# Fox attention: the per-head pipeline of query/key projection, row maxima and score loop is rescheduled uniformly for all heads

A Trainium2 kernel in Tile, reviewed for correctness before it was run.

## The reference

~~~python
import math
import jax, jax.numpy as jnp
from jax import lax
import numpy as np
D_MODEL = 1024
BATCH = 1
SEQ = 1024
DEPTH = 1
SSM_GROUP = 16
SSM_GROUPS = D_MODEL // 32
SSM_WIDTH = SSM_GROUP * SSM_GROUPS
SSM_STATE = 64
DT_MIN = 1e-3
DT_MAX = 1e-1
FOX_HEAD_DIM = 64
FOX_HEADS = D_MODEL // 128
FOX_WIDTH = FOX_HEADS * FOX_HEAD_DIM
Q_BLOCK = 128
MEM_LEN = 256
MEM_HEADS = 4
MEM_HEAD_DIM = 128
MEM_WIDTH = MEM_HEADS * MEM_HEAD_DIM
FFN_HIDDEN = -(-8 * D_MODEL // (3 * 256)) * 256
N_BRANCHES = 2
RMS_EPS = 1e-6
SPLIT_Q = SSM_WIDTH
SPLIT_K = SPLIT_Q + FOX_WIDTH
SPLIT_V = SPLIT_K + FOX_WIDTH
SPLIT_F = SPLIT_V + FOX_WIDTH
SPLIT_G = SPLIT_F + FOX_HEADS
IN_WIDTH = SPLIT_G + N_BRANCHES * D_MODEL
kernel_name = "hybrid_s5_fox_gated_block"
def rms_norm(x, gain):
    xf = x.astype(jnp.float32)
    y = xf * lax.rsqrt(jnp.mean(xf * xf, axis=-1, keepdims=True) + RMS_EPS)
    return (y * gain.astype(jnp.float32)).astype(x.dtype)
def _linear_recurrence_op(left, right):
    a1, b1 = left
    a2, b2 = right
    return a1 * a2, a2 * b1 + b2
def s5_ssm(u, lam_re, lam_im, log_dt, b_re, b_im, c_re, c_im, d_skip):
    bsz, seq, _ = u.shape
    f32 = jnp.float32
    uf = u.astype(f32).reshape(bsz, seq, SSM_GROUPS, SSM_GROUP)
    lam = lax.complex(lam_re.astype(f32), lam_im.astype(f32))
    dt = jnp.exp(log_dt.astype(f32))[:, None]
    lam_bar = jnp.exp(lam * dt)
    b = lax.complex(b_re.astype(f32), b_im.astype(f32))
    b_bar = ((lam_bar - 1.0) / lam)[..., None] * b
    c = lax.complex(c_re.astype(f32), c_im.astype(f32))
    bu = jnp.einsum('gpn,blgn->blgp', b_bar, uf.astype(jnp.complex64))
    a = jnp.broadcast_to(lam_bar, bu.shape)
    _, states = lax.associative_scan(_linear_recurrence_op, (a, bu), axis=1)
    y = jnp.einsum('gnp,blgp->blgn', c, states).real
    y = y + d_skip.astype(f32).reshape(SSM_GROUPS, SSM_GROUP) * uf
    return y.reshape(bsz, seq, SSM_WIDTH).astype(u.dtype)
def forgetting_attention(q, k, v, f_logit):
    bsz, seq, n_heads, head_dim = q.shape
    log_f = jax.nn.log_sigmoid(f_logit.astype(jnp.float32))
    cum = jnp.cumsum(log_f, axis=1).transpose(0, 2, 1)
    kh = k.transpose(0, 2, 1, 3)
    vh = v.transpose(0, 2, 1, 3)
    n_blocks = seq // Q_BLOCK
    q_blocks = q.transpose(0, 2, 1, 3).reshape(bsz, n_heads, n_blocks, Q_BLOCK, head_dim).transpose(2, 0, 1, 3, 4)
    c_blocks = cum.reshape(bsz, n_heads, n_blocks, Q_BLOCK).transpose(2, 0, 1, 3)
    starts = jnp.arange(n_blocks, dtype=jnp.int32) * Q_BLOCK
    key_pos = jnp.arange(seq, dtype=jnp.int32)
    scale = head_dim ** -0.5
    def one_block(args):
        qb, cb, start = args
        s = jnp.einsum('bhqd,bhkd->bhqk', qb, kh).astype(jnp.float32) * scale
        s = s + cb[..., :, None] - cum[..., None, :]
        q_pos = start + jnp.arange(Q_BLOCK, dtype=jnp.int32)
        causal = key_pos[None, :] <= q_pos[:, None]
        s = jnp.where(causal, s, -jnp.inf)
        p = jax.nn.softmax(s, axis=-1)
        return jnp.einsum('bhqk,bhkd->bhqd', p.astype(vh.dtype), vh)
    out = lax.map(one_block, (q_blocks, c_blocks, starts))
    return out.transpose(1, 0, 3, 2, 4).reshape(bsz, seq, n_heads * head_dim)
def memory_cross_attention(n, m, w_q, w_kv, w_o):
    bsz, seq, _ = n.shape
    mem_len = m.shape[1]
    q = (n @ w_q).reshape(bsz, seq, MEM_HEADS, MEM_HEAD_DIM)
    k, v = jnp.split(m @ w_kv, 2, axis=-1)
    k = k.reshape(bsz, mem_len, MEM_HEADS, MEM_HEAD_DIM)
    v = v.reshape(bsz, mem_len, MEM_HEADS, MEM_HEAD_DIM)
    s = jnp.einsum('blhd,bmhd->bhlm', q, k).astype(jnp.float32) * (MEM_HEAD_DIM ** -0.5)
    p = jax.nn.softmax(s, axis=-1)
    o = jnp.einsum('bhlm,bmhd->blhd', p.astype(v.dtype), v).reshape(bsz, seq, MEM_WIDTH)
    return o @ w_o
def setup_inputs(seed: int = 0) -> dict:
    key = jax.random.key(seed)
    ks = jax.random.split(key, 32)
    f32 = jnp.float32
    L = DEPTH
    def nrm(k, shape, fan_in):
        return jax.random.normal(k, shape, f32) * (fan_in ** -0.5)
    def gain(k, shape):
        return 1.0 + 0.01 * jax.random.normal(k, shape, f32)
    n_idx = jnp.arange(SSM_STATE, dtype=f32)
    lam_re = -0.5 + 0.01 * jax.random.normal(ks[4], (L, SSM_GROUPS, SSM_STATE), f32)
    lam_im = math.pi * n_idx + 0.01 * jax.random.normal(ks[5], (L, SSM_GROUPS, SSM_STATE), f32)
    log_dt = jax.random.uniform(ks[6], (L, SSM_GROUPS), f32, math.log(DT_MIN), math.log(DT_MAX))
    return {
        "x": jax.random.normal(ks[0], (BATCH, SEQ, D_MODEL), f32),
        "mem": jax.random.normal(ks[1], (BATCH, MEM_LEN, D_MODEL), f32),
        "norm_mix": gain(ks[2], (L, D_MODEL)),
        "w_in": nrm(ks[3], (L, D_MODEL, IN_WIDTH), D_MODEL),
        "b_forget": jax.random.uniform(ks[7], (L, FOX_HEADS), f32, 1.0, 5.0),
        "lam_re": lam_re,
        "lam_im": lam_im,
        "log_dt": log_dt,
        "b_re": nrm(ks[8], (L, SSM_GROUPS, SSM_STATE, SSM_GROUP), 2 * SSM_GROUP),
        "b_im": nrm(ks[9], (L, SSM_GROUPS, SSM_STATE, SSM_GROUP), 2 * SSM_GROUP),
        "c_re": nrm(ks[10], (L, SSM_GROUPS, SSM_GROUP, SSM_STATE), SSM_STATE),
        "c_im": nrm(ks[11], (L, SSM_GROUPS, SSM_GROUP, SSM_STATE), SSM_STATE),
        "d_skip": jax.random.normal(ks[12], (L, SSM_WIDTH), f32),
        "w_glu": nrm(ks[13], (L, SSM_WIDTH, 2 * D_MODEL), SSM_WIDTH),
        "w_fox_o": nrm(ks[14], (L, FOX_WIDTH, D_MODEL), FOX_WIDTH),
        "w_mix_out": nrm(ks[15], (L, D_MODEL, D_MODEL), D_MODEL),
        "norm_mem_q": gain(ks[16], (L, D_MODEL)),
        "norm_mem_kv": gain(ks[17], (L, D_MODEL)),
        "w_mem_q": nrm(ks[18], (L, D_MODEL, MEM_WIDTH), D_MODEL),
        "w_mem_kv": nrm(ks[19], (L, D_MODEL, 2 * MEM_WIDTH), D_MODEL),
        "w_mem_o": nrm(ks[20], (L, MEM_WIDTH, D_MODEL), MEM_WIDTH),
        "norm_ffn": gain(ks[21], (L, D_MODEL)),
        "w_ffn_in": nrm(ks[22], (L, D_MODEL, 2 * FFN_HIDDEN), D_MODEL),
        "w_ffn_out": nrm(ks[23], (L, FFN_HIDDEN, D_MODEL), FFN_HIDDEN),
        "norm_final": gain(ks[24], (D_MODEL,)),
    }
def reference(x, mem, norm_mix, w_in, b_forget, lam_re, lam_im, log_dt, b_re, b_im, c_re, c_im,
              d_skip, w_glu, w_fox_o, w_mix_out, norm_mem_q, norm_mem_kv, w_mem_q, w_mem_kv,
              w_mem_o, norm_ffn, w_ffn_in, w_ffn_out, norm_final):
    bsz, seq, _ = x.shape
    h = x
    for l in range(DEPTH):
        u = rms_norm(h, norm_mix[l])
        proj = u @ w_in[l]
        u_ssm, q, k, v, f_logit, gate_logits = jnp.split(
            proj, [SPLIT_Q, SPLIT_K, SPLIT_V, SPLIT_F, SPLIT_G], axis=-1)
        y_ssm = jax.nn.gelu(s5_ssm(u_ssm, lam_re[l], lam_im[l], log_dt[l], b_re[l], b_im[l],
                                   c_re[l], c_im[l], d_skip[l]))
        glu_a, glu_b = jnp.split(y_ssm @ w_glu[l], 2, axis=-1)
        out_a = glu_a * jax.nn.sigmoid(glu_b)
        att = forgetting_attention(
            q.reshape(bsz, seq, FOX_HEADS, FOX_HEAD_DIM),
            k.reshape(bsz, seq, FOX_HEADS, FOX_HEAD_DIM),
            v.reshape(bsz, seq, FOX_HEADS, FOX_HEAD_DIM),
            f_logit + b_forget[l])
        out_b = att @ w_fox_o[l]
        gate_a, gate_b = jnp.split(jax.nn.sigmoid(gate_logits), 2, axis=-1)
        h = h + (gate_a * out_a + gate_b * out_b) @ w_mix_out[l]
        h = h + memory_cross_attention(rms_norm(h, norm_mem_q[l]), rms_norm(mem, norm_mem_kv[l]),
                                       w_mem_q[l], w_mem_kv[l], w_mem_o[l])
        f_a, f_b = jnp.split(rms_norm(h, norm_ffn[l]) @ w_ffn_in[l], 2, axis=-1)
        h = h + (jax.nn.silu(f_a) * f_b) @ w_ffn_out[l]
    return rms_norm(h, norm_final)
_drawn_inputs = setup_inputs
def setup_inputs(seed=0):
    import zlib
    import numpy as np
    out = dict(_drawn_inputs(seed))
    spreads = {}
    factors = {'norm_mix': 8.0,
     'lam_re': 8.0,
     'lam_im': 3.051,
     'log_dt': 3.111,
     'b_re': 4.258,
     'b_im': 4.321,
     'c_re': 4.341,
     'c_im': 4.284,
     'norm_mem_q': 8.0,
     'norm_mem_kv': 8.0,
     'norm_ffn': 7.681,
     'norm_final': 5.708}
    for name, (base, spread) in spreads.items():
        noise = np.random.default_rng([zlib.crc32(name.encode()), seed]).standard_normal(out[name].shape)
        drawn = base * np.exp(spread * noise) if base else spread * noise
        out[name] = __import__('jax').numpy.asarray(drawn.astype(out[name].dtype))
    for name, factor in factors.items():
        out[name] = (out[name] * factor).astype(out[name].dtype)
    return out
~~~

## The kernel before

This version passed the check below.

Parts that the change does not touch are left out, as marked.

~~~python
from collections import namedtuple
from contextlib import ExitStack, contextmanager, nullcontext
import concourse.bass as bass
import concourse.tile as tile
from concourse import mybir
from concourse.masks import make_identity
from concourse._compat import with_exitstack
F32 = mybir.dt.float32
F32R = mybir.dt.float32r
I32 = mybir.dt.int32
BF16 = mybir.dt.bfloat16
POOL = mybir.EngineType.Pool
AF = mybir.ActivationFunctionType
ALU = mybir.AluOpType
AX = mybir.AxisListType
PSUM = bass.MemoryType.PSUM
DRAM = bass.MemoryType.DRAM
P = 128
D = 1024
L = 1024
NT = 8
GRP = 32
NH = 8
DH = 64
ML = 256
MH = 4
FH = 2816
EPS = 1e-6
SLOT = 1040
RAW = 1072
WSLOT = 1088
NEG = -1.0e30
PSLOT = (0, 0, 1, 2, 3, 3, 4, 5, 5, 6, 7, 8, 9, 10, 10, 11)
RSLOT = (1, 2, 2, 3, 4, 4, 5, 6, 7, 7, 8, 8)
RSLOT_LATE = (0, 1, 2, 3, 4, 4, 5, 5, 6, 6, 7, 7)
ORDER_IN = """
X60 Fn Fm G0 F1 D2 F0 G1 D3 F2 D0 Qn F3 An Qm Bn Cn Am Sn Bm Q1 Cm Tn1 Sm Tn0 En10 En00 en10 Tm1 W2 en00 Em10 w2
Tm0 Q0 em10 Em00 A0 B0 em00 C0 W3 K2 S1 Q2 w3 T10 D4 S0 k2 T11 F6 W0 K3 j2 E110 w0 E111 Q3 D1 e110 e111 D5 E100 A1
K0 F5 B1 E101 e100 k3 e101 C1 W4 S2 Q6 w4 T00 T21 k0 T01 E000 D7 S3 W1 V0 e000 E010 w1 E011 E001 W5 D6 e001 e010
K1 F4 E210 e011 D8 E211 w5 Q5 F7 D9 Y1 e210 W7 e211 j3 T20 j0 k1 w7 V1 E200 E201 W6 e200 e201 Db j1 Da w6 Q4 T31
T30 A2 E310 B2 V2 E311 e310 E300 e311 E301 C2 W8 S5 e300 V3 e301 Q7 S4 w8 T40 v0 T41 E400 y0 T51 E401 U00 W9 e400
e401 A3 B3 C3 E510 w9 E511 v1 E410 Wb e510 e511 y1 T50 Z2 S6 E411 U10 E500 Z0 E501 wb Wa L0 Y0 e500 e501 wa S7 T60
U30 E600 e410 E601 e411 e600 e601 u10 u00 T70 u30 T71 E700 T61 E701 e700 U20 E710 e701 E610 e710 E711 L1 E611 e711
e610 e611 u20 U01 U11 u01 O0 o0 U21 u11 O1 o1 U31 u21 u31
"""
C_U, C_Q, C_K, C_V, C_G = 0, 512, 1024, 1536, 2056
MAGIC = 12582912.0
RSQRT_BITS = 1597463007.0
INV_LN2 = 1.4426950408889634
LN2_HI = 0.693359375
LN2_LO = -2.12194440e-4
INV_2PI = 0.15915494309189535
TWO_PI_1 = 6.28125
TWO_PI_2 = 1.934051513671875e-3
TWO_PI_3 = 6.283185307179586 - TWO_PI_1 - TWO_PI_2
EXP_C = [1.0 / 5040, 1.0 / 720, 1.0 / 120, 1.0 / 24, 1.0 / 6, 0.5, 1.0]
SIN_C = [1.0 / 6227020800, -1.0 / 39916800, 1.0 / 362880, -1.0 / 5040, 1.0 / 120, -1.0 / 6]
COS_C = [1.0 / 479001600, -1.0 / 3628800, 1.0 / 40320, -1.0 / 720, 1.0 / 24, -0.5]
def f32(ap):
    return ap.bitcast(F32)
class Act:
    def __init__(self, pool, tag, bufs, nk, n, kg=2, name="a"):
        self.kg, self.width = kg, D // kg
        def mk(s):
            return [[pool.tile([P, D], F32R, tag=tag, bufs=bufs, name=f"{name}{s}{k}_{h}")
                     .rearrange("p (k c) -> p k c", k=kg)
                     for h in range(n // self.width)] for k in range(nk // kg)]
        self.hi, self.lo = mk("h"), mk("l")
    def rhs(self, k, h):
        return tuple(t[k // self.kg][h][:, k % self.kg, :] for t in (self.hi, self.lo))
    def tok(self, k, t, nk=1):
        h, o = divmod(t * P, self.width)
        i = k % self.kg
        return tuple(a[k // self.kg][h][:, i:i + nk, o:o + P] if nk > 1 else a[k // self.kg][h][:, i, o:o + P]
                     for a in (self.hi, self.lo))
def weave(main, side, lead=0):
    n, m, done = len(main) - lead, len(side), 0
    for i, f in enumerate(main):
        f()
        want = m if i + 1 == len(main) else max(0, (i + 1 - lead) * m // max(n, 1))
        while done < want:
            side[done]()
            done += 1
class Shared:
    def __init__(self, pool):
        self.pool = pool
    def tmp(self, name, dt=F32):
        return self.pool.tile([P, D], dt, tag="tmp", bufs=5, name=name)
    def half(self, name, dt=F32):
        return self.pool.tile([P, 512], dt, tag="half", bufs=8, name=name)
class Block:
    BANKS = {"mm": 3, "sc": 2, "pv": 2, "misc": 1}
    def __init__(self, ctx, tc):
        self.tc, self.nc = tc, tc.nc
        nc = self.nc
        self.V, self.A, self.G, self.T, self.S = nc.vector, nc.scalar, nc.gpsimd, nc.tensor, nc.sync
        self.const = ctx.enter_context(tc.tile_pool(name="const", bufs=1))
        self.small = ctx.enter_context(tc.tile_pool(name="small", bufs=3))
        self.wpool = ctx.enter_context(tc.tile_pool(name="wpool", bufs=4))
        self.dram = ctx.enter_context(tc.tile_pool(name="dram", bufs=1, space=DRAM))
        self.psum = ctx.enter_context(tc.tile_pool(name="psum", bufs=2, space=PSUM))
        self.ident = self.const.tile([P, P], F32, name="ident")
        make_identity(nc, self.ident)
        self.mhalf = self.const.tile([P, 2], F32, name="mhalf")
        nc.vector.memset(self.mhalf, -0.5)
        self.junk = self.const.tile([P, 512], BF16, name="junk")
        self.nbank = 0
        self.chain = {}
    def bank(self, tag=None):
        if tag is None:
            self.nbank = (self.nbank + 1) % 5
            tag = ("mm", "sc", "mm", "sc", "mm")[self.nbank]
        return self.psum.tile([P, 512], F32, tag=tag, bufs=self.BANKS[tag], name=tag)
    @contextmanager
    def in_order(self, but=()):
# ... lines 116 to 121 left out
        for i in traced[n:]:
            if i.engine in but:
                continue
            if i.engine in self.chain:
                self.tc.add_manual_dep(i, self.chain[i.engine], mybir.DependencyInfo(
# ... lines 127 to 130 left out
    def wload(self, pieces, cols, pool_lo=False, behind=None):
        raw = self.wpool.tile([P, RAW], F32, tag="raw", bufs=2, name="raw")
# ... lines 133 to 135 left out
        hi = self.wpool.tile([P, WSLOT], F32R, tag="whi", name="whi")
        lo = self.wpool.tile([P, WSLOT], F32R, tag="wlo", name="wlo")
# ... lines 138 to 144 left out
    def mm3(self, ps, lh, ll, rh, rl, first, last):
        T = self.T
# ... lines 147 to 156 left out
    def rstd(self, src):
        ss = self.small.tile([P, 2], F32, name="ss")
        for i in range(2):
            self.A.activation(self.junk, src[:, 512 * i:512 * i + 512], AF.Square, scale=1.0 / 32, accum_out=ss[:, i:i + 1])
        return self.rsqrt(ss, parts=2)
    def rsqrt(self, ms, pool=True, parts=1):
        V, n = self.V, ms.shape[-1] // parts
        v, ri, t = [self.small.tile([P, n], dt, name=f"{s}{n}") for s, dt in (("ms", F32), ("r0", I32), ("rt", F32))]
        r = f32(ri)
        if parts == 2:
            V.tensor_scalar(out=v, in0=ms[:, 0:1], scalar1=ms[:, 1:2], scalar2=EPS, op0=ALU.add, op1=ALU.add)
        else:
# ... lines 169 to 178 left out
    def bcast_gain(self, pool, g):
        gb = pool.tile([P, D], F32, tag="gbc", bufs=1, name="gbc")
# ... lines 181 to 205 left out
    def exp_parts(self, tile_, X):
        V = self.V
# ... lines 208 to 219 left out
    def sincos(self, pool, X, n, tag):
        V = self.V
        def tl(s):
            if s in ("k", "h2"):
                return pool.tile([P, 256], F32, tag="craw", bufs=2, name=f"{tag}_{s}")[:, :n]
            return pool.tile([P, n], F32, tag=f"{tag}_{s}", bufs=1, name=f"{tag}_{s}")
# ... lines 226 to 247 left out
def hybrid_block_kernel(ctx: ExitStack, tc: tile.TileContext, x, mem, norm_mix, w_in, b_forget,
# ... lines 249 to 251 left out
    B = Block(ctx, tc)
# ... lines 253 to 258 left out
    u_d = B.dram.tile([4, 8, P, P], F32, name="u_d")
    y_d = B.dram.tile([4, 2, 8, P, P], F32, name="y_d")
    gate_d = B.dram.tile([2 * D, L], F32, name="gate_d")
    att_d = B.dram.tile([2, NH * DH, L], F32, name="att_d")
    cum_d = B.dram.tile([NH, 2, L], F32, name="cum_d")
    rd_d = B.dram.tile([NH, L], F32, name="rd_d")
    kv_d = B.dram.tile([4, P, D], F32, name="kv_d")
    mt_d = B.dram.tile([8, 4, P, 512], F32, name="mt_d")
    big = ctx.enter_context(tc.tile_pool(name="big", bufs=16))
    uT = Act(big, "big", 16, 8, L, name="u")
    with tc.tile_pool(name="ssm", bufs=1) as sp:
        s5 = S5(B, sp, lam_re[0], lam_im[0], log_dt[0], b_re[0], b_im[0], c_re[0], c_im[0], d_skip[0])
        with tc.tile_pool(name="xin", bufs=1) as xp:
            gates = Gates(B, w_in)
            prepared = stage_in(B, xp, s5, gates, x, mem, norm_mix[0], norm_mem_kv[0], w_in, w_mem_kv, uT, u_d, kv_d)
        with tc.tile_pool(name="qp", bufs=1, reuse_waits="tile") as qp:
# ... lines 275 to 277 left out
    sh = Shared(ctx.enter_context(tc.tile_pool(name="sh", bufs=1, reuse_waits="tile")))
    wg_d = B.dram.tile([4, P, 2 * D], F32, name="wg_d")
    glu = Glu(B, sh, yT, wg_d, gate_d)
    with tc.tile_pool(name="fox", bufs=1, reuse_waits="tile") as fp:
        Fox(B, fp, sh, uT, w_in, b_forget[0], cum_d, rd_d, att_d).run(y_d, yT, aT, w_glu, wg_d,
                                                                       [f for j in range(4) for f in glu.values(j)])
    with tc.tile_pool(name="st2", bufs=1, reuse_waits="tile") as s2:
        stage_tail(B, big, s2, sh, x, glu, aT, gate_d, kv_d, mt_d, w_fox_o, w_mix_out, norm_mem_q[0], w_mem_q,
                   w_mem_o, norm_ffn[0], w_ffn_in, w_ffn_out, norm_final, out)
def stage_in(B, xp, s5, gates, x, mem, g_mix, g_kv, w_in, w_mem_kv, uT, u_d, kv_d):
    V, A, T, S, small = B.V, B.A, B.T, B.S, B.small
    junk = xp.tile([P, D], BF16, name="junk")
# ... lines 290 to 292 left out
    def xtile(name="xt"):
        return xp.tile([P, D], F32, tag="xt", bufs=12, name=name)
# ... lines 295 to 300 left out
    def square(t):
        i = t if t < 0 else t // 2
        if i not in ss:
            ss[i] = small.tile([P, 1 if t < 0 else 2], F32, name="ss1" if t < 0 else "ss2", bufs=2 if t < 0 else 4)
        c = 0 if t < 0 else t % 2
        A.activation(junk, tiles[t], AF.Square, scale=1.0 / 32, accum_out=ss[i][:, c:c + 1])
    def root_start(i):
        n = 1 if i < 0 else 2
        v, ri, t_ = [small.tile([P, n], dt, name=f"{s}{n}") for s, dt in (("ms", F32), ("r0", I32), ("rt", F32))]
# ... lines 310 to 334 left out
    def wget(i):
# ... lines 336 to 343 left out
        elif i % 3 == 2:
            raw[i] = xp.tile([P, D], F32, tag="xraw", bufs=1, name="xraw")
        else:
            raw[i] = B.wpool.tile([P, RAW], F32, tag="raw", bufs=2, name="raw")[:, :D]
# ... lines 348 to 355 left out
    def whi(i):
        hi["w", i] = [B.wpool.tile([P, WSLOT], F32R, tag=t_, name=t_)[:, :D] for t_ in ("whi", "wlo")]
# ... lines 358 to 366 left out
    def half(kind, i):
        if not kv:
            kv.extend(xp.tile([P, D], F32R, tag="kv", bufs=4, name="kv") for _ in range(4))
# ... lines 370 to 391 left out
    def ssm_out(q, h):
        if h == 0:
            hi["u", q] = xp.tile([P, D], F32, tag="kv", bufs=4, name="us")
# ... lines 395 to 416 left out
class Gates:
    def __init__(self, B, w_in):
        self.B, self.w_in, self.raw, self.w = B, w_in, {}, {}
    def load(self, p, n):
        raw = self.raw[p, n] = self.B.wpool.tile([P, RAW], F32, tag="raw", bufs=2, name="raw")[:, :D]
        src = self.w_in[4 * n * P:4 * (n + 1) * P, C_G + 256 * p:C_G + 256 * (p + 1)]
        self.B.S.dma_start(raw.rearrange("p (k c) -> p k c", k=4), src.rearrange("(k p) c -> p k c", p=P))
    def hi(self, p, n):
        self.w[p, n] = [self.B.wpool.tile([P, WSLOT], F32R, tag=t_, name=t_)[:, :D] for t_ in ("whi", "wlo")]
# ... lines 426 to 431 left out
class MixSums:
    def __init__(self, B, pool, w, t_d):
        self.B, self.pool, self.w, self.t_d, self.rows = B, pool, w, t_d, {}
    def fetch(self, p, i):
        t_ = self.rows[p, i] = self.pool.tile([P, D], F32, tag="wo", bufs=3, name="wo")
# ... lines 437 to 443 left out
def stage_ssm(B, s5, qp, gates, prepared, mixed, uT, gate_d, u_d, y_d):
    A = B.A
# ... lines 446 to 457 left out
    def gate(j, h):
# ... lines 459 to 461 left out
        gs = qp.tile([P, 512], F32, tag="gs", bufs=2, name="gs")
        A.activation(gs, ps, AF.Sigmoid)
        A.dma_start(gate_d[j * P:(j + 1) * P, 512 * h:512 * h + 512], gs)
    for q in range(4):
# ... lines 466 to 479 left out
        at(b + 6, lambda q=q: s5.store(q, y_d))
    for p, (i0, i1, i2) in enumerate(((22, 23, 25), (24, 26, 27), (26, 28, 29), (28, 30, 31))):
        at(i0, lambda p=p: mixed.fetch(p, 0))
        at(i1, lambda p=p: mixed.fetch(p, 1))
# ... lines 484 to 504 left out
def stage_tail(B, big, s2, sh, x, glu, aT, gate_d, kv_d, mt_d, w_fox_o, w_mix_out, g_mq, w_mem_q, w_mem_o, g_ffn,
# ... lines 506 to 508 left out
    def bslot(dt=F32, name="b"):
        return big.tile([P, D], dt, tag="big", name=name)
    def slot(dt=F32, name="t"):
        return s2.tile([P, D], dt, tag="t", bufs=NS2, name=name)
# ... lines 513 to 531 left out
    mc_d = B.dram.tile([8, 4, P, 512], F32, name="mc_d")
# ... lines 533 to 552 left out
    AHEAD_IN = 2
    w_d = B.dram.tile([AHEAD_IN, 7, P, D], F32, name="w_d")
    pre = {}
    def ahead(j):
# ... lines 557 to 566 left out
        def plain():
            hl, _ = pair(0)
            B.split(*hl, pre[j][0])
            for i, t_ in enumerate(hl):
                keep(i, t_)
        def sums():
# ... lines 573 to 581 left out
            B.split(*w6, ra[:, :512])
            for i, t_ in enumerate(hl):
                keep(2 + i, t_)
        def seventh():
# ... lines 586 to 588 left out
        def rest():
# ... lines 590 to 592 left out
            B.split(*w4, ra[:, 512:])
            for i, t_ in enumerate(hl):
                keep(5 + i, t_)
        return [fetch, plain, sums, seventh, rest]
# ... lines 597 to 605 left out
    def product_set(sets, ops, seq, np_):
        def mm(m, i):
# ... lines 608 to 610 left out
            gi = slice(i * P, (i + 1) * P)
            for k, (l_, r_) in enumerate(((lh, rh), (lh, rl), (ll, rh))):
                T.matmul(ps, l_[:, gi], r_, start=n in (1, 2, 7) and p == 0 and k == 0,
                         stop=p == np_ - 1 and k == 2, skip_group_check=True)
        return mm
    TERMS = {1: (0, 0, ALU.add), 2: (0, 0, ALU.add), 6: (4, 0, ALU.add), 7: (4, 1, ALU.subtract),
# ... lines 617 to 623 left out
    def m_get(m):
# ... lines 625 to 631 left out
        if own:
            r_ = sh.half("or")
            S.dma_start(r_, src)
            t_ = B.wpool.tile([P, WSLOT], F32R, tag=("whi", "wlo")[m % 2], name="wb")[:, :D]
# ... lines 636 to 658 left out
    MLAST, MAHEAD = 3, 5
    weave([lambda j=j: glu_steps(j) for j in range(8)], [f for j in range(AHEAD_IN) for f in ahead(j)])
    fox_part(5)
    a_sums(mixed.pop(4), mixed.pop(5), 512, mc_d, 2, kept)
# ... lines 663 to 670 left out
    gcol = small.tile([P, 8], F32, name="gcol", bufs=1)
    grow = small.tile([8, P], F32, name="grow", bufs=1)
# ... lines 673 to 679 left out
    def norm(t):
        if t % 4 == 0:
            u2[t // 4] = Act(s2, "t", NS2, 8, 512, name=f"u2{t // 4}")
        xs = s2.tile([P, D], F32, tag="xs", bufs=1, name="xs")
# ... lines 684 to 689 left out
    def mq_weights(h):
        raw = B.wpool.tile([P, RAW], F32, tag="raw", bufs=2, name="raw")[:, :D]
# ... lines 692 to 694 left out
        hl = [B.wpool.tile([P, WSLOT], F32R, tag=t_, name=t_)[:, :D] for t_ in ("whi", "wlo")]
# ... lines 696 to 703 left out
    wq = []
    for m, (n, p) in enumerate(mseq):
        if n == 3 and p > 3 - MLAST:
            break
# ... lines 708 to 711 left out
        if n in (7, 5, 4) and p % 2 == 0 and len(wq) < MH:
            wq.append(mq_weights(len(wq)))
        if p == 3:
            for i in range(4):
# ... lines 716 to 723 left out
    def mem_q(h, hf):
        ps = B.bank()
        B.gemm_t(ps, *wq[h], u2[hf], 0, 8)
        B.split(*qT.rhs(h, hf), ps)
    weave([lambda h=h: mem_q(h, 0) for h in range(MH)], [lambda t=t: norm(t) for t in range(4, 8)])
    kth, ktl, vh, vl = [slot(F32R, "kv") for _ in range(4)]
    gf = B.bcast_gain(s2, g_ffn)
    sc = float(DH * 2) ** -0.5
    pts, oT, pes = {}, {}, {}
    def mem_scores(hf, b, tt):
        t = 4 * hf + tt
        pe = sh.half("pe")
        mx = small.tile([P, 2], F32, name="mx")
        sm = small.tile([P, 2], F32, name="sm")
# ... lines 738 to 783 left out
    def cross(hf):
        steps = [(b, tt) for b in range(2) for tt in range(4)]
        fs = []
        for i in range(len(steps) + 1):
            if i < len(steps):
                fs.append(lambda s=steps[i]: mem_scores(hf, *s))
            if i > 0:
                fs.append(lambda s=steps[i - 1]: mem_turn(hf, *s))
                if steps[i - 1][1] == 3:
                    fs.append(lambda b=steps[i - 1][0]: mem_values(hf, b))
        return fs
    for i, s_ in enumerate((kth, ktl, vh, vl)):
        S.dma_start(f32(s_), kv_d[i])
    weave([lambda h=h: mem_q(h, 1) for h in range(MH)], cross(0))
    NF = FH // P
    copied = {}
    h_d = B.dram.tile([NT, P, D], F32, name="h_d")
    x_d = B.dram.tile([4, P, D], F32, name="x_d")
    r_d = B.dram.tile([4, P, D], F32, name="r_d")
# ... lines 803 to 817 left out
    def norm_blocks(t):
        i = t % 4
        xs = s2.tile([P, D], F32, tag="xs", bufs=1, name="xs")
# ... lines 821 to 849 left out
    def w_fetch(j):
        raws[j] = B.wpool.tile([P, RAW], F32, tag="raw", bufs=2, name="raw")[:, :D], tmp("rawb")
# ... lines 852 to 855 left out
    def wpair(j):
        if j < 0:
            return slot(F32R, "wh0"), slot(F32R, "wl0")
        return [B.wpool.tile([P, WSLOT], F32R, tag=t_, name=t_)[:, :D] for t_ in ("whi", "wlo")]
    def w_kept(j, n, t_):
        S.dma_start(f32(t_), w_d[j, n])
    def w_first(j):
        if j < AHEAD_IN:
            a_ = wpair(j - 1 if j == 0 else j)
            for i, t_ in enumerate(a_):
                w_kept(j, i, t_)
            wts[j, 1], wts[j, 2] = [[t_[:, o:o + 512] for t_ in a_] for o in (0, 512)]
# ... lines 868 to 872 left out
    def w_sums(j):
        b_, e_ = wpair(j), slot(F32R, "we")
        if j < AHEAD_IN:
            for i, t_ in enumerate((*b_, e_)):
                w_kept(j, 2 + i, t_)
            wts[j, 5], wts[j, 6] = [[t_[:, o:o + 512] for t_ in b_] for o in (0, 512)]
# ... lines 879 to 892 left out
    def w_last(j):
        d_ = slot(F32R, "wdh"), slot(F32R, "wdl")
        wts[j, 3], wts[j, 4] = [[t_[:, o:o + 512] for t_ in d_] for o in (0, 512)]
        if j < AHEAD_IN:
            for i, t_ in enumerate(d_):
                w_kept(j, 5 + i, t_)
            return
# ... lines 900 to 902 left out
    def prod(j, n, ps, first):
        wh, wl = [t_.rearrange("p (k c) -> p k c", k=4) for t_ in wts.pop((j, n))]
        hi, lo = comb[(None, "A11", "A12", "S4", "A22", "S1", "S2", "S3")[n]]
        for k in range(4):
            rh, rl = hi[k // 2][:, k % 2, :], lo[k // 2][:, k % 2, :]
            for i, (l_, r_) in enumerate(((wh, rh), (wh, rl), (wl, rh))):
                T.matmul(ps, l_[:, k, :], r_, start=first and k == 0 and i == 0, stop=k == 3 and i == 2,
                         skip_group_check=True)
# ... lines 911 to 918 left out
    def middle(j):
# ... lines 920 to 926 left out
        c1 = ev[j, "c1"] = sh.half("c1")
        copied["c1"] = A.copy(c1, b1)
        V.scalar_tensor_tensor(out=c1, in0=c1, scalar=-1.0, in1=b3, op0=ALU.mult, op1=ALU.subtract)
    def end(j):
# ... lines 931 to 941 left out
    NP = NF // 2
    c_d = B.dram.tile([8, NP, P, 512], F32, name="c_d")
    t_d = B.dram.tile([8, NP, P, 512], F32, name="t_d")
# ... lines 945 to 948 left out
    def out_fetch(p, ins):
        wout[p] = s2.tile([P, D], F32, tag="gbc", bufs=1, name="wo1"), s2.tile([P, D], F32, tag="xs", bufs=1, name="wo2")
# ... lines 951 to 959 left out
    wo = [B.wblock(w_mem_o, k, 1, 0, D) for k in range(MH)]
    weave([lambda t=t: mem_out(t) for t in range(4)], cross(1) + [lambda t=t: norm_blocks(t) for t in range(2)])
    w_first(0)
    weave([lambda t=t: mem_out(t) for t in range(4, 8)], [lambda t=t: norm_blocks(t) for t in range(2, 6)])
    w_sums(0)
    start(0)
# ... lines 966 to 994 left out
    LAST, AHEAD = 3, 7
    ORDER = (1, 2, 6, 7, 5, 4, 3)
    seq = [(n, p) for n in ORDER for p in range(NP)]
    ops, Hf = {}, {}
    ssq = small.tile([P, 2 * NT], F32, name="ssq", bufs=1)
    def o_get(m):
# ... lines 1001 to 1009 left out
        hl = wpair(0) if m < 4 else (bslot(F32R, "oh"), bslot(F32R, "ol"))
        with B.behind(copied["c1"] if 3 < m < AHEAD else None):
            B.split(*hl, r_)
        ops[m] = halves(*hl)
# ... lines 1014 to 1027 left out
    def root_start(t):
        v, ri, w = [small.tile([P, 1], dt, name=f"f{n}") for n, dt in (("ms", F32), ("r0", I32), ("rt", F32))]
# ... lines 1030 to 1051 left out
    o_mm = product_set(sets, ops, seq, NP)
    for m, (n, p) in enumerate(seq):
        if n == 3 and p >= NP - LAST:
            break
# ... lines 1056 to 1135 left out
class S5:
# ... lines 1137 to 1139 left out
    def load(self, part):
# ... lines 1141 to 1143 left out
        def pt(name, shape, dt=F32):
            return sp.tile([P] + shape, dt, name=name)
        if part == 0:
            self.rows = sp.tile([48, P], F32, name="prow")
            S.dma_start(self.rows[0:16, :], lam_re.rearrange("(j two) p -> j (two p)", two=2))
            S.dma_start(self.rows[16:32, :], lam_im.rearrange("(j two) p -> j (two p)", two=2))
            self.ldr = sp.tile([48, 2], F32, name="ldr")
            S.dma_start(self.ldr[32:48, :], log_dt.rearrange("(j two) -> j two", two=2))
            self.craw = []
            for src in (c_re, c_im):
                cr = sp.tile([P, 256], F32, tag="craw", bufs=2, name="craw").rearrange("p (h q) -> p h q", h=2)
                for h in range(2):
                    for two in range(2):
                        S.dma_start(cr[:, h, 64 * two:64 * two + 64],
                                    src.rearrange("(j two) m p -> two j m p", two=2)[two, 8 * h:8 * h + 8])
                self.craw.append(cr)
            self.braw = [pt("b_re", [16, 16]), pt("b_im", [16, 16])]
            for t_, src in zip(self.braw, (b_re, b_im)):
# ... lines 1162 to 1177 left out
    def prepare(self):
        B, sp, cT, bb, dbc, par = self.B, self.sp, self.cT, self.braw, self.dbc, self.par
        V, A, G = B.V, B.A, B.G
        lr, li, ld = par[:, 0:16], par[:, 16:32], par[:, 32:48]
        def pt(name, shape, dt=F32):
            return sp.tile([P] + shape, dt, name=name)
# ... lines 1184 to 1190 left out
        mult = [1, 2, 3, 4, 5, 6, 7, 8, 16, 32, 64, 128, 256, 512]
        for i, m in enumerate(mult):
            V.tensor_scalar(out=mt[:, i, :], in0=th, scalar1=float(m), scalar2=None, op0=ALU.mult)
            if i < 8:
                V.tensor_scalar(out=ka[:, i, :], in0=a, scalar1=float(m), scalar2=None, op0=ALU.mult)
        share = dict(zip("xc k r p ib".split(), "h s c sn cs".split()))
        p_, s_ = B.exp_parts(lambda s: sp.tile([P, 14 * 16], F32, tag=f"trg_{share[s]}", bufs=1, name=f"ela_{s}")[:, :128],
                             ka.rearrange("p k j -> p (k j)"))
        R = pt("R", [8, 16])
# ... lines 1200 to 1236 left out
        tb = sp.tile([P, 256], F32, tag="craw", bufs=2, name="tb").rearrange("p (j n) -> p j n", j=16)
# ... lines 1238 to 1257 left out
    def t2(self, name, bufs=1):
        return self.qp.tile([P, 512], F32, tag=f"q_{name}", bufs=bufs, name=name)
    def slot(self, name, bufs=1):
        return self.qp.tile([P, D], F32, tag=name, bufs=bufs, name=name)
# ... lines 1262 to 1275 left out
    def outputs(self, q):
        V = self.B.V
# ... lines 1278 to 1292 left out
    def rotations(self, q):
        V, t2 = self.B.V, self.t2
        j4 = slice(4 * q, 4 * q + 4)
        EC, ES = [t2(n).rearrange("p (j c) -> p j c", j=4) for n in ("EC", "ES")]
# ... lines 1297 to 1313 left out
    def turn_weights(self, q):
        B = self.B
        V, A, G, T, S = B.V, B.A, B.G, B.T, B.S
# ... lines 1317 to 1339 left out
    def states(self, q):
        B, t2 = self.B, self.t2
        V, A, G, T = B.V, B.A, B.G, B.T
# ... lines 1343 to 1377 left out
    def out(self, q):
        B = self.B
        Tt = self.Tt
        xg, Gm, St = self.use
        self.yh = self.qp.tile([P, D], F32R, name="yh")
        self.yl = self.qp.tile([P, D], F32R, name="yl")
# ... lines 1384 to 1394 left out
    def store(self, q, y_d):
        for i, y in enumerate((self.yh, self.yl)):
            self.B.S.dma_start(y_d[q, i].rearrange("t (m g) c -> (t m) g c", g=8), f32(y).rearrange("p (g c) -> p g c", g=8))
Projection = namedtuple("Projection", "load split parts evac")
class Fox:
    def __init__(self, B, fp, sh, uT, w_in, b_forget, cum_d, rd_d, att_d):
        self.B, self.fp, self.sh, self.uT, self.w_in, self.b_forget = B, fp, sh, uT, w_in, b_forget
        self.cum_d, self.rd_d, self.att_d = cum_d, rd_d, att_d
    def prepare_v(self):
        fp, G = self.fp, self.B.G
        self.vh = [fp.tile([P, SLOT], F32R, tag="vhi", bufs=4, name="vhi").rearrange("p (k h d) -> p k h d", k=2, h=NH)
                   for _ in range(4)]
        self.vl = [fp.tile([P, D], F32R, tag="vlo", bufs=4, name="vlo").rearrange("p (k c) -> p k c", k=2)
                   for _ in range(4)]
        for v_ in self.vh:
            G.memset(f32(v_[:, :, :, 64:65]), 1.0)
        self.fl = self.sh.half("fl")[:, :NT * NH].rearrange("p (t h) -> p t h", t=NT)
        self.wv = {}
        for b, (c0, n) in ((1, (256, 264)), (0, (0, 256))):
            self.wv[b] = [self.B.wblock(self.w_in, 4 * kk, 4, C_V + c0, n, behind=self.B.ordered) for kk in range(2)]
    def values_of_v(self, b, t):
        B = self.B
        V, A = B.V, B.A
# ... lines 1418 to 1429 left out
    def log_forget(self):
        B, fp, V, S = self.B, self.fp, self.B.V, self.B.S
        bfb = fp.tile([P, NH], F32, name="bfb")
# ... lines 1433 to 1436 left out
        V.tensor_tensor(out=xl.rearrange("p (t h) -> p t h", t=NT), in0=self.fl,
                        in1=bfb.unsqueeze(1).to_broadcast([P, NT, NH]), op=ALU.add)
        V.tensor_scalar(out=ax, in0=xl, scalar1=-1.0, scalar2=None, op0=ALU.mult)
        V.tensor_tensor(out=ax, in0=ax, in1=xl, op=ALU.min)
# ... lines 1441 to 1453 left out
    def cumulate(self):
        B, fp, xl = self.B, self.fp, self.logf
        V, A, G, T, S = B.V, B.A, B.G, B.T, B.S
        cum = fp.tile([NH, L], F32, tag="num", name="cum")
        ones8 = self.sh.half("ones8")[0:NH]
        G.memset(ones8, 1.0)
        for b in range(2):
            ps = B.bank("misc")
            for t in range(4):
                T.transpose(ps[0:NH, t * P:(t + 1) * P], xl[:, (4 * b + t) * NH:(4 * b + t + 1) * NH], B.ident)
            V.tensor_tensor_scan(out=cum[:, 512 * b:512 * b + 512], data0=ones8, data1=ps[0:NH, :],
                                 initial=0.0 if b == 0 else cum[:, 511:512], op0=ALU.mult, op1=ALU.add)
        cch = fp.tile([NH, L], F32R, tag="rb", bufs=2, name="cch")
        A.copy(cch, cum)
        S.dma_start(self.cum_d[:, 0, :], f32(cch))
        for b in range(2):
            cs = slice(512 * b, 512 * b + 512)
            cl = fp.tile([NH, 512], F32R, tag="pl", bufs=4, name="cl")
            V.tensor_sub(cl, cum[:, cs], f32(cch[:, cs]))
            S.dma_start(self.cum_d[:, 1, cs], f32(cl))
    def setup(self):
        fp, G = self.fp, self.B.G
        self.hb = [[self.sh.tmp("hb", F32R) if i == 0 else fp.tile([P, L], F32R, name=f"hb{s}") for s in range(4)]
# ... lines 1477 to 1480 left out
        self.tri = fp.tile([P, 512], F32, name="tri")
# ... lines 1482 to 1484 left out
        self.trk = fp.tile([P, P], F32, name="trk")
# ... lines 1486 to 1490 left out
    def project(self, h):
        B = self.B
        V, A, S = B.V, B.A, B.S
        K1, K2, Q1, Q2 = self.hb[h % 2]
        def load(behind=None):
            src = lambda c: self.w_in[:, c + h * DH:c + (h + 1) * DH].rearrange("(k p) c -> p k c", p=P)
            raw = self.raw[h] = B.wpool.tile([P, RAW], F32, tag="raw", bufs=2, name="raw")[:, :D]
# ... lines 1498 to 1501 left out
        def parted(behind=None):
            wh = B.wpool.tile([P, WSLOT], F32R, tag="whi", name="whi")[:, :D]
            wl = B.wpool.tile([P, WSLOT], F32R, tag="wlo", name="wlo")[:, :D]
# ... lines 1505 to 1507 left out
        def part(hf, k):
# ... lines 1509 to 1512 left out
            B.mm3(self.pj[h, hf], wh[:, k, :], wl[:, k, :], rh, rl, k == 0, k == 7)
        def evac(hf):
            if hf == 1 and h > 1:
                self.gate_rows(h)
# ... lines 1517 to 1525 left out
        return Projection(load, parted, [lambda hf=hf, k=k: part(hf, k) for hf in range(2) for k in range(8)],
                          [lambda: evac(0), lambda: evac(1)])
    def gate_rows(self, h):
        K1, K2, Q1, Q2 = self.hb[h % 2]
        self.B.S.dma_start(f32(K1[64:66, :]), self.cum_d[h])
        self.B.S.dma_start(f32(Q1[66:68, :]), self.cum_d[h])
    def row_max(self, h):
        B = self.B
        K1, K2, Q1, Q2 = self.hb[h % 2]
        def unit(qb, b):
            if qb == 0:
                self.mc[h] = B.small.tile([P, 2, NT], F32, name="mc")
# ... lines 1538 to 1548 left out
    def max_row(self, h):
        B = self.B
# ... lines 1551 to 1554 left out
        mr = B.small.tile([NT, P], F32R, tag="mr", bufs=1, name="mr")
        B.V.tensor_scalar(out=mr, in0=pm[0:NT, 0:P], scalar1=-1.0, scalar2=None, op0=ALU.mult)
        B.S.dma_start(f32(self.hb[h % 2][2][68:69, :]).rearrange("o (a b) -> o a b", a=NT), f32(mr))
    def scores(self, h, qc, kt):
        B, fp = self.B, self.fp
        V, A, G, T = B.V, B.A, B.G, B.T
# ... lines 1561 to 1570 left out
        pl = fp.tile([P, 512], F32R, tag="pl", bufs=4, name="pl")
        pf = self.sh.half("pf")
        self.exp = A.activation(pf[:, off:], ps[:, off:], AF.Exp)
        if (qc, kt) in ((0, 2), (1, 0), (1, 2), (1, 4)) and h < NH - 2:
            self.mark = V.tensor_copy(ph[:, off:], pf[:, off:])
            G.tensor_sub(pl[:, off:], pf[:, off:], f32(ph[:, off:]))
        else:
            A.copy(ph[:, off:], pf[:, off:])
            self.mark = V.tensor_sub(pl[:, off:], pf[:, off:], f32(ph[:, off:]))
        self.hi_todo.append((h, qc, kt, off, ph, pl))
    def values_hi(self):
        u = h, qc, kt, off, ph, pl = self.hi_todo.pop(0)
        self.lo_todo.append(u)
        if kt == 0:
            if qc == 0:
                self.num[h] = self.fp.tile([65, L], F32, tag="num", name="num")
            self.pvs[h, qc] = self.B.bank("pv")
        ps = self.pvs[h, qc]
        va, vl = self.vh[kt // 2][:, kt % 2, h, :], self.vl[kt // 2][:, kt % 2, h * DH:(h + 1) * DH]
        self.B.T.matmul(ps[0:65, off:], va, ph[:, off:], start=kt == 0, stop=False)
        self.B.T.matmul(ps[0:64, off:], vl, ph[:, off:], start=False, stop=False)
    def values_lo(self):
        h, qc, kt, off, ph, pl = self.lo_todo.pop(0)
        ps = self.pvs[h, qc]
        last = kt == 4 * qc + 3
        self.B.T.matmul(ps[0:65, off:], self.vh[kt // 2][:, kt % 2, h, :], pl[:, off:], start=False, stop=last)
        if last:
            self.B.A.copy(self.num[h][:, 512 * qc:512 * qc + 512], ps[0:65, :])
            if qc == 1:
                self.finish(h)
    def finish(self, h):
        B, S = self.B, self.B.S
        num = self.num[h]
        rc = B.small.tile([P, NT], F32, name="rc")
        S.dma_start(rc, num[64:65, :].rearrange("o (p c) -> o p c", c=NT))
        B.V.reciprocal(rc, rc)
        S.dma_start(self.rd_d[h].rearrange("(p c) -> p c", c=NT), rc)
        rb = self.fp.tile([64, L], F32, tag="rb", bufs=2, name="rb")
        self.spread = S.dma_start(rb, self.rd_d[h].partition_broadcast(64))
        self.rb[h] = rb
    def divide(self, h):
        B, S = self.B, self.B.S
        num, rb = self.num.pop(h), self.rb.pop(h)
        B.V.tensor_mul(num[0:64, :], num[0:64, :], rb)
        hi = self.fp.tile([64, L], F32R, tag="rb", bufs=2, name="ahi")
        lo = self.fp.tile([64, L], F32R, tag="rb", bufs=2, name="alo")
        B.split(hi, lo, num[0:64, :])
        if h < NH - 2:
            for i, a in enumerate((hi, lo)):
                S.dma_start(self.att_d[i, h * DH:(h + 1) * DH, :], f32(a))
        else:
            r = slice((h % 2) * DH, (h % 2 + 1) * DH)
            for hf in range(2):
                for dst, a in zip(self.aT.rhs(h // 2, hf), (hi, lo)):
                    S.dma_start(f32(dst[r, :]), f32(a[:, 512 * hf:512 * hf + 512]))
    def run(self, y_d, yT, aT, w_glu, w_d, filler):
        B, fp, S = self.B, self.fp, self.B.S
        self.aT = aT
        self.prepare_v()
        for t in range(NT):
            self.values_of_v(1, t)
        self.log_forget()
        self.setup()
        def load_y(k, h):
            for i, dst in enumerate(yT.rhs(k, h)):
                S.dma_start(f32(dst).rearrange("p (t c) -> p t c", t=4),
                            y_d[k, i, 4 * h:4 * h + 4].rearrange("t p c -> p t c"))
        def load_att(k):
            for h in range(2):
                for i, dst in enumerate(aT.rhs(k, h)):
                    S.dma_start(f32(dst), self.att_d[i, k * P:(k + 1) * P, 512 * h:512 * h + 512])
        pro = [self.project(h) for h in range(NH)]
        for h in range(2):
            loaded = pro[h].load()
            pro[h].split(self.logged if h else None)
        with B.tc.issue_after(loaded.ins):
            for k in range(4):
                S.dma_start(w_d[k].rearrange("(m g) c -> m g c", g=8),
                            w_glu[k * P:(k + 1) * P].rearrange("(g m) c -> m g c", m=16))
        for f in pro[0].parts[:8] + pro[0].evac[:1] + pro[0].parts[8:] + pro[0].evac[1:]:
            f()
        self.cumulate()
        for t in range(4):
            self.values_of_v(0, t)
        for h in range(2):
            self.gate_rows(h)
        for f in pro[1].parts[:4]:
            f()
        weave(pro[1].parts[4:8] + pro[1].evac[:1] + pro[1].parts[8:], self.row_max(0))
        copied = pro[1].evac[1]()
        self.values_of_v(0, 4)
        self.max_row(0)
        pro[2].load()
        pro[2].split(copied)
        pro[3].load()
        for t in range(5, 7):
            self.values_of_v(0, t)
        units = [(qc, kt) for qc in range(2) for kt in range(4 * qc + 4)]
        for h in range(NH):
            side = {i: [] for i in range(12)}
            late = h == NH - 2
            if late:
                for i, f in enumerate(pro[h + 1].parts[8:]):
                    side[i // 2].append(f)
                side[3].append(pro[h + 1].evac[1])
            if h + 1 < NH:
                for i, f in enumerate(self.row_max(h + 1)):
                    side[(RSLOT_LATE if late else RSLOT)[i]].append(f)
                side[9].append(lambda: self.max_row(h + 1))
            if h + 2 < NH:
                n = 8 if h + 3 == NH else 16
                for i, f in enumerate(pro[h + 2].parts[:n]):
                    side[i if n == 8 else PSLOT[i]].append(f)
                side[9].append(pro[h + 2].evac[0])
                if n == 16:
                    side[11].append(pro[h + 2].evac[1])
            if h + 3 < NH:
                side[9].append(lambda: pro[h + 3].split(self.exp))
            if h > 0 and h + 3 < NH:
                side[5].append(lambda: pro[h + 3].load(self.spread))
            if h == 0:
                side[0].append(lambda: self.values_of_v(0, 7))
            if late:
                for k in range(8):
                    side[4 + k].append(lambda k=k: load_y(k // 2, k % 2))
            if h == NH - 1:
                for k in range(3):
                    side[6 + k].append(lambda k=k: load_att(k))
                for i, f in enumerate(filler):
                    side[i * 12 // len(filler)].append(f)
            for i, u in enumerate(units):
                self.scores(h, *u)
                for f in side[i]:
                    f()
                if len(self.hi_todo) > 2:
                    self.values_hi()
                if len(self.lo_todo) > 1:
                    self.values_lo()
                if h and i == 4:
                    with B.tc.issue_after(self.mark.ins):
                        self.divide(h - 1)
        while self.hi_todo:
            self.values_hi()
        while self.lo_todo:
            self.values_lo()
        self.divide(NH - 1)
_INS = ["x", "mem", "norm_mix", "w_in", "b_forget", "lam_re", "lam_im", "log_dt", "b_re", "b_im", "c_re", "c_im",
        "d_skip", "w_glu", "w_fox_o", "w_mix_out", "norm_mem_q", "norm_mem_kv", "w_mem_q", "w_mem_kv", "w_mem_o",
        "norm_ffn", "w_ffn_in", "w_ffn_out", "norm_final"]
_OUTS = [((1, 1024, 1024), "float32")]
def kernel(**inputs):
    import numpy as _np
    import concourse.bacc as _bacc
    import concourse.tile as _tile
    from concourse import mybir as _mybir
    from concourse.bass_utils import run_bass_kernel_spmd as _run
    nc = _bacc.Bacc("TRN2", target_bir_lowering=False, num_devices=1, dynamic_dma_scratch_size=1024)
    arrays, args = {}, []
    for name in _INS:
        a = _np.ascontiguousarray(inputs[name])
        arrays[f"in_{name}_dram"] = a
        args.append(nc.dram_tensor(f"in_{name}_dram", a.shape, _mybir.dt.from_np(a.dtype), kind="ExternalInput").ap())
    for i, (shape, dtype) in enumerate(_OUTS):
        dt = _mybir.dt.from_np(_np.dtype(dtype))
        args.append(nc.dram_tensor(f"out_{i}_dram", shape, dt, kind="ExternalOutput").ap())
    with _tile.TileContext(nc) as tc:
        hybrid_block_kernel(tc, *args)
    r = _run(nc, [arrays], core_ids=[0])
    got = tuple(r.results[0][f"out_{i}_dram"] for i in range(len(_OUTS)))
    return got[0]
~~~

## The change

The schedule used so far only for the last pair of heads becomes the schedule for every head. While head h runs its twelve score units, the tensor engine finishes the second token half of head h+1's projection in units 0 to 3. It then computes the first half of head h+2's projection in units 4 to 11. The row maxima of head h+1 start at unit 0 from the half that is already there. The prologue computes only half of head 1's projection and fills the freed space with value tiles, so head 0's scores start sooner.

~~~diff
--- before.py
+++ after.py
@@ -30,10 +30,9 @@
 RAW = 1072
 WSLOT = 1088
 NEG = -1.0e30
 PSLOT = (0, 0, 1, 2, 3, 3, 4, 5, 5, 6, 7, 8, 9, 10, 10, 11)
-RSLOT = (1, 2, 2, 3, 4, 4, 5, 6, 7, 7, 8, 8)
-RSLOT_LATE = (0, 1, 2, 3, 4, 4, 5, 5, 6, 6, 7, 7)
+RSLOT = (0, 1, 2, 3, 4, 4, 5, 5, 6, 6, 7, 7)
 ORDER_IN = """
 X60 Fn Fm G0 F1 D2 F0 G1 D3 F2 D0 Qn F3 An Qm Bn Cn Am Sn Bm Q1 Cm Tn1 Sm Tn0 En10 En00 en10 Tm1 W2 en00 Em10 w2
 Tm0 Q0 em10 Em00 A0 B0 em00 C0 W3 K2 S1 Q2 w3 T10 D4 S0 k2 T11 F6 W0 K3 j2 E110 w0 E111 Q3 D1 e110 e111 D5 E100 A1
 K0 F5 B1 E101 e100 k3 e101 C1 W4 S2 Q6 w4 T00 T21 k0 T01 E000 D7 S3 W1 V0 e000 E010 w1 E011 E001 W5 D6 e001 e010
@@ -1655,36 +1654,30 @@
         for h in range(2):
             self.gate_rows(h)
         for f in pro[1].parts[:4]:
             f()
-        weave(pro[1].parts[4:8] + pro[1].evac[:1] + pro[1].parts[8:], self.row_max(0))
-        copied = pro[1].evac[1]()
-        self.values_of_v(0, 4)
+        weave(pro[1].parts[4:8] + [lambda t=t: self.values_of_v(0, t) for t in (4, 5)], self.row_max(0))
+        copied = pro[1].evac[0]()
         self.max_row(0)
         pro[2].load()
         pro[2].split(copied)
         pro[3].load()
-        for t in range(5, 7):
-            self.values_of_v(0, t)
+        self.values_of_v(0, 6)
         units = [(qc, kt) for qc in range(2) for kt in range(4 * qc + 4)]
         for h in range(NH):
             side = {i: [] for i in range(12)}
             late = h == NH - 2
-            if late:
+            if h + 1 < NH:
                 for i, f in enumerate(pro[h + 1].parts[8:]):
                     side[i // 2].append(f)
                 side[3].append(pro[h + 1].evac[1])
-            if h + 1 < NH:
                 for i, f in enumerate(self.row_max(h + 1)):
-                    side[(RSLOT_LATE if late else RSLOT)[i]].append(f)
+                    side[RSLOT[i]].append(f)
                 side[9].append(lambda: self.max_row(h + 1))
             if h + 2 < NH:
-                n = 8 if h + 3 == NH else 16
-                for i, f in enumerate(pro[h + 2].parts[:n]):
-                    side[i if n == 8 else PSLOT[i]].append(f)
-                side[9].append(pro[h + 2].evac[0])
-                if n == 16:
-                    side[11].append(pro[h + 2].evac[1])
+                for i, f in enumerate(pro[h + 2].parts[:8]):
+                    side[4 + i].append(f)
+                side[11].append(pro[h + 2].evac[0])
             if h + 3 < NH:
                 side[9].append(lambda: pro[h + 3].split(self.exp))
             if h > 0 and h + 3 < NH:
                 side[5].append(lambda: pro[h + 3].load(self.spread))
~~~

## The check

The check is the build for the chip, then a run in the instruction-level simulator with its race detector on. The run must end, and the outputs must be finite and agree with the reference within bounds. The ways it can end:

A. it passes
B. a data race: two accesses to the same memory (SBUF, PSUM or DRAM) that nothing orders, a PSUM bank conflict among them
C. a semaphore race: a wait that different increments can meet, or an increment or clear that is not ordered with a wait and can change what the wait sees
D. deadlock or hang: instructions wait on each other for ever, whether the build finds the cycle, the simulator stops, or the run times out
E. NaN or inf turns up in an output or on the way
F. wrong values: finite, but they differ from the reference by more than the check allows
G. a read of memory that was never written or still holds another tile's data, or an access out of bounds
H. the build refuses the kernel: no space, an operand or instruction that the hardware rules do not allow, or a check of the builder such as low-precision accumulation
I. the chip stops the program with an error

## The review, before the run

**Coverage and order of parts.** Head 1 runs `parts[:4]` and `parts[4:8]`, then `evac[0]` in the prologue. `parts[8:]` and `evac[1]` follow in head 0. For later heads, `parts[:8]` and `evac[0]` run in head h-2, and `parts[8:]` and `evac[1]` in head h-1. Each part runs once. Value tiles 0–3, 4, 5, 6 and 7 are each produced once, the last in head 0's unit 0, before the first `values_hi`.

**Double buffer `hb[h % 2]`.** `evac[0]` of head h+2 now sits in `side[11]`, after the last `scores(h, 1, 7)`. `evac[1]` of head h+1 sits in unit 3 of head h, when head h-1's scores are already issued. Tile orders both against the earlier readers. Safe.

**Weights.** `whi` and `wlo` have four slots each. After the prologue they hold two `wv[0]` blocks, head 1 and head 2. `wv[0]` is freed after `values_of_v(0, 7)`, and head 1 after unit 3. The split of head 3 in unit 9 therefore finds a slot. Later at most three projections are live. The `raw` loads are unchanged.

**PSUM.** `BANKS` uses 3+2+2+1 = 8 banks. The old schedule opened the second projection bank (unit 5) before `evac[0]` (unit 9); now the two accumulations do not overlap. If projection and `max_row` share `misc`, `max_row` waits for `evac[0]`, which does not depend on it. The old code had the same pattern at h = 5. No cycle found.

**`uT` and `big`.** The last readers, head 7's `parts[8:]`, stay in head 6 units 0–3, before `load_y`. Unchanged.

**Row maxima against projection halves.** There are 12 units. The four with qb < 4 need only half 0 and land in units 0–3. The others land from unit 4 on, after `evac[1]`. For q and k data this is right.

**Row maxima against the gate rows.** This place deserves the least trust. K1 rows 64:66 and Q1 rows 66:68 hold the cumulative log forget values. For h > 1 the only visible writer is `if hf == 1 and h > 1: self.gate_rows(h)`, inside `evac(1)`, and it writes all 1024 columns. `evac[1]` of head h+1 is now appended to `side[3]`, while `RSLOT` puts the first three row-max units in sides 0, 1 and 2.

Tile honours program order between conflicting accesses. If row_max contracts the gate rows, query rows 0–383 of heads 2 to 7 take their maximum with the gates of head h-1, still in the same buffer. Nothing flags this, because those bytes are written and belong to the same tile. Heads 0 and 1 are safe through the early `gate_rows` calls.

The row_max matmul is not shown, but it must include the gates. Here `norm_mix` is scaled by 8, so scores have a standard deviation near 64 and the gates fall by about 2 per token. An ungated maximum would be about 100 too high.

A wrong shift cancels in softmax only while `exp(s - m)` stays in range, within about ±87. Two heads' gates differ by a walk of about 5 per token, plus a drift where their `b_forget` differ. Over 40–60 tokens that reaches 30–40 at one sigma, and more with drift. True maxima sit that far back in a few percent of rows.

Above 88, `pf` is inf and `pf - ph` is NaN. Far below, the denominator is 0 and the reciprocal is inf. The old code did this only for head 7 (`RSLOT_LATE`) and could survive by luck. Now five more heads are exposed, roughly 1900 more rows. One bad row spreads through the later block sums.

**Other checks.** `RSLOT_LATE` has no remaining visible use. If `evac[0]` returned None, `split(None)` is already a used form.

Chances: A 28, B 2, C 1, D 5, E 54, F 6, G 2, H 1, I 1.

Forecast: E.

## The result

The version produced NaN or inf.

~~~text
NonfiniteError: unnamed has 54 nonfinite elements, 0.2197265625%
~~~

## The repair

A later version passed the same check. Against the failing version:

~~~diff
--- before.py
+++ after.py
@@ -25,19 +25,19 @@
 ML = 256
 MH = 4
 FH = 2816
 EPS = 1e-6
 SLOT = 1040
 RAW = 1072
 WSLOT = 1088
 NEG = -1.0e30
 PSLOT = (0, 0, 1, 2, 3, 3, 4, 5, 5, 6, 7, 8, 9, 10, 10, 11)
-RSLOT = (0, 1, 2, 3, 4, 4, 5, 5, 6, 6, 7, 7)
+RSLOT = (1, 1, 2, 3, 4, 4, 5, 5, 6, 6, 7, 7)
 ORDER_IN = """
 X60 Fn Fm G0 F1 D2 F0 G1 D3 F2 D0 Qn F3 An Qm Bn Cn Am Sn Bm Q1 Cm Tn1 Sm Tn0 En10 En00 en10 Tm1 W2 en00 Em10 w2
 Tm0 Q0 em10 Em00 A0 B0 em00 C0 W3 K2 S1 Q2 w3 T10 D4 S0 k2 T11 F6 W0 K3 j2 E110 w0 E111 Q3 D1 e110 e111 D5 E100 A1
 K0 F5 B1 E101 e100 k3 e101 C1 W4 S2 Q6 w4 T00 T21 k0 T01 E000 D7 S3 W1 V0 e000 E010 w1 E011 E001 W5 D6 e001 e010
 K1 F4 E210 e011 D8 E211 w5 Q5 F7 D9 Y1 e210 W7 e211 j3 T20 j0 k1 w7 V1 E200 E201 W6 e200 e201 Db j1 Da w6 Q4 T31
 T30 A2 E310 B2 V2 E311 e310 E300 e311 E301 C2 W8 S5 e300 V3 e301 Q7 S4 w8 T40 v0 T41 E400 y0 T51 E401 U00 W9 e400
 e401 A3 B3 C3 E510 w9 E511 v1 E410 Wb e510 e511 y1 T50 Z2 S6 E411 U10 E500 Z0 E501 wb Wa L0 Y0 e500 e501 wa S7 T60
 U30 E600 e410 E601 e411 e600 e601 u10 u00 T70 u30 T71 E700 T61 E701 e700 U20 E710 e701 E610 e710 E711 L1 E611 e711
 e610 e611 u20 U01 U11 u01 O0 o0 U21 u11 O1 o1 U31 u21 u31
@@ -1505,20 +1505,18 @@
                 B.split(wh, wl, self.raw.pop(h))
             self.pj[h] = [t.rearrange("p (k c) -> p k c", k=8) for t in (wh, wl)]
         def part(hf, k):
             if k == 0:
                 self.pj[h, hf] = B.bank("mm")
             wh, wl = self.pj[h]
             rh, rl = self.uT.rhs(k, hf)
             B.mm3(self.pj[h, hf], wh[:, k, :], wl[:, k, :], rh, rl, k == 0, k == 7)
         def evac(hf):
-            if hf == 1 and h > 1:
-                self.gate_rows(h)
             ps = self.pj.pop((h, hf))
             cs = slice(512 * hf, 512 * hf + 512)
             A.activation(Q1[0:64, cs], ps[0:64, :], AF.Copy, scale=0.125)
             A.copy(K1[0:64, cs], ps[64:128, :])
             V.scalar_tensor_tensor(out=Q2[64:128, cs], in0=ps[0:64, :], scalar=0.125, in1=f32(Q1[0:64, cs]),
                                    op0=ALU.mult, op1=ALU.subtract)
             V.tensor_sub(K2[0:64, cs], ps[64:128, :], f32(K1[0:64, cs]))
             A.activation(Q2[0:64, cs], ps[0:64, :], AF.Copy, scale=0.125)
             return A.copy(K2[64:128, cs], ps[64:128, :])
@@ -1670,18 +1668,19 @@
                 for i, f in enumerate(pro[h + 1].parts[8:]):
                     side[i // 2].append(f)
                 side[3].append(pro[h + 1].evac[1])
                 for i, f in enumerate(self.row_max(h + 1)):
                     side[RSLOT[i]].append(f)
                 side[9].append(lambda: self.max_row(h + 1))
             if h + 2 < NH:
                 for i, f in enumerate(pro[h + 2].parts[:8]):
                     side[4 + i].append(f)
+                side[11].append(lambda: self.gate_rows(h + 2))
                 side[11].append(pro[h + 2].evac[0])
             if h + 3 < NH:
                 side[9].append(lambda: pro[h + 3].split(self.exp))
             if h > 0 and h + 3 < NH:
                 side[5].append(lambda: pro[h + 3].load(self.spread))
             if h == 0:
                 side[0].append(lambda: self.values_of_v(0, 7))
             if late:
                 for k in range(8):
~~~

## Which parts matter

Each of these was run through the same check:

- only the part of the repair at lines 34 to 34 (from `RSLOT = (0, 1, 2, 3, 4, 4, 5, 5, 6, 6, 7, 7)`) of the failing version: produced NaN or inf, as before
- only the part of the repair at lines 1514 to 1515 (from `if hf == 1 and h > 1:`) of the failing version: gave wrong values ("output 0 (1, 1024, 1024): relative error 9.759e-01 (under 2e-2 is asked for); farthest at (0, 545, 0): -15.597922325134277 for 18.290931701660156")
- only the part of the repair at lines 1679 to 1679 (from `side[11].append(pro[h + 2].evac[0])`) of the failing version: passed the check

## Why

**The fault.** Row maxima and scores of one head use different forget gates. The gate values sit in K1 rows 64:66 and Q1 rows 66:68 of `hb[h % 2]`, a buffer that heads h and h+2 share. For heads 2 to 7 the only call that refreshes them is `self.gate_rows(h)` under `if hf == 1 and h > 1:`, inside `evac(1)`.

Before the change, heads 2 to 6 ran `evac[1]` in unit 11, two heads ahead. That was before any of their row-max units.

After it, `side[3].append(pro[h + 1].evac[1])` applies to every head, and `RSLOT` starts `(0, 1, 2, 3,`. Within head h the code order is:

- Units 0, 1 and 2 run the first three row-max units of head h+1.
- Unit 3 runs the last two projection parts, then `evac[1]` with `gate_rows(h+1)`, then the fourth row-max unit.

For h from 1 to 6 the first three units therefore read the gates of head h-1. Tile keeps this order, because these reads and the later gate write conflict and it is the program order. The bytes are written and the tile is the same one, so no race or stale-read check objects.

`max_row` then stores the negated maximum in Q1 row 68. The scores of head h+1 come after unit 3 and use the right gates with that wrong maximum. Softmax cancels a wrong shift only while the exponentials stay in range. Too small a maximum overflows `AF.Exp`; too large a one empties the row sum that `V.reciprocal(rc, rc)` inverts.

**The message.** 54 elements at 0.2197265625% means a region of 24576 elements. That is 64 × 384, the size of `ps[0:64, off:]` in `values_hi` if `off` is 128. The reciprocal tile `rc` has only 128 × 8 = 1024 elements. The count would fit nonfinite value sums, but 24576 factors in other ways and the message names no instruction.

**The repair.** The added `side[11].append(lambda: self.gate_rows(h + 2))` is the cure, and by itself it passed. In code order it follows the last `scores` call of head h, the previous user of that buffer. It precedes unit 0 of head h+1, where `row_max(h + 2)` begins under the failing version's `RSLOT`. This restores the data rather than silencing a check.

Removing the two lines in `evac` is tidying. With the new call present, they only write the same gates again. Removed without it, the run gave wrong values, "relative error 9.759e-01". Heads 2 to 7 then keep the gates of heads 0 and 1 for both maxima and scores. The shift matches again, so the result is finite but wrong. This contrast supports the mismatch, rather than staleness itself, as the source of the nonfinite values.

The `RSLOT` edit does not cure the fault and is not needed for the cure. Alone it still produced NaN or inf, since three units still precede `evac[1]`. The single-line repair passed with the first unit still in slot 0.

**The older version.** It had the same order for one head: `RSLOT_LATE` with `evac[1]` in unit 3 when `late` is true, so head 7's first three row-max units used head 5's gates. It passed the check all the same: the defect was already there, and the change widened it to heads 2 to 6. The repair also covers head 7.

**Not settled.** The body of `row_max` is left out, so the contraction over the gate rows is inferred from the runs. Which head, row and instruction went nonfinite first is not shown.

## On a chip

Yes, this would do harm on a chip. The wrong order is in the code itself and the semaphores that Tile derives would keep it, so the first three row-max units of heads 2 to 7 would use another head's gates there too. Which rows overflow or empty on silicon is not shown; this rests on the code.

## The review in hindsight

The forecast was right, and one step decided it: "`evac[1]` of head h+1 is now appended to `side[3]`, while `RSLOT` puts the first three row-max units in sides 0, 1 and 2." The review did not stop at the q and k halves, which were in order. It asked who writes the other rows of the same tiles and found `gate_rows` tied to the second half.

It also saw that `RSLOT_LATE` had done the same for head 7 and "could survive by luck". That agrees with the earlier version passing.

It named `pf`, `pf - ph` and the reciprocal as places where inf or NaN would arise. The message confirms none of them: at `off` 128 a `pf` slice has 49152 elements and `rc` has 1024, while the message implies 24576 and names no instruction. The size of the drift was an estimate that no run confirms.

## What to carry to other kernels

When a stage is moved earlier or its producer later, list every row of the tiles it reads and find the last writer of each, including writes hidden inside a helper named for something else. In a double-buffered tile, a missed refresh leaves initialised data from two trips back, and neither the race detector nor the uninitialised-memory check objected to that here. Check that a softmax shift is computed from the same operands as the scores it is subtracted from, or that the difference stays in the range of the exponential: a matching stale pair gave finite wrong values here, and a mismatch in heads 2 to 7 gave nonfinite ones. A special-case schedule that passed on one head is not proof that it is right for all heads.
